# A change to a kernel

A Trainium2 kernel in raw Bass. Each change is traced through the code before it is run; then its result is given, and at the end why.

## The inputs

From the reference program:

~~~python
D_MODEL = 1024
BATCH = 1
SEQ = 128
DEPTH = 2
DEC_BATCH = 1
DEC_SEQ = 512
PAST_LEN = 128
GRID_W = 64
HEAD_DIM = 64
MLA_HEADS = 8
MLA_Q_LORA = 256
MLA_KV_LORA = 128
MLA_NOPE = 64
MLA_ROPE = 32
MLA_V = 64
SWA_HEADS = 4
SWA_KV_HEADS = 2
SWA_GROUP = SWA_HEADS // SWA_KV_HEADS
SWA_WINDOW = 128
SWA_BLOCK = 128
NA_HEADS = 4
NA_KH_MAX = 8
NA_KW = 16
N_GROUPS = 4
EXPERTS_PER_GROUP = 4
N_EXPERTS = N_GROUPS * EXPERTS_PER_GROUP
EXPERT_FF = 256
TOP_K = 2
N_MOD = 6
Q_BLOCK = 128
ROPE_THETA = 10000.0
EPS = 1e-6
MASK_VALUE = -1e30
MLA_SCALE = (MLA_NOPE + MLA_ROPE) ** -0.5
HEAD_SCALE = HEAD_DIM ** -0.5
MIX_WIDTH = MLA_HEADS * MLA_V + SWA_HEADS * HEAD_DIM + NA_HEADS * HEAD_DIM
IN_SWA = (SWA_HEADS + 2 * SWA_KV_HEADS) * HEAD_DIM
IN_NA = 3 * NA_HEADS * HEAD_DIM
D_IN = MLA_Q_LORA + MLA_KV_LORA + MLA_ROPE + IN_SWA + IN_NA
kernel_name = 'hybrid_dit_mla_swa_na_hmoe_step'
~~~

The reference program's inputs, by name, type and shape:

~~~text
x_prompt: float32 [1, 128, 1024]
x_sample: float32 [1, 512, 1024]
cache_mla_ckv: float32 [1, 2, 128, 128]
cache_mla_kpe: float32 [1, 2, 128, 32]
cache_swa_k: float32 [1, 2, 128, 2, 64]
cache_swa_v: float32 [1, 2, 128, 2, 64]
cache_na_k: float32 [1, 2, 128, 4, 64]
cache_na_v: float32 [1, 2, 128, 4, 64]
c: float32 [1, 1024]
c_ctx: float32 [1024]
w_mod: float32 [2, 1024, 6144]
b_mod: float32 [2, 6144]
norm1: float32 [2, 1024]
norm2: float32 [2, 1024]
w_in: float32 [2, 1024, 1696]
g_qa: float32 [2, 256]
w_uq: float32 [2, 256, 768]
g_kva: float32 [2, 128]
w_ukv: float32 [2, 128, 1024]
swa_sink: float32 [2, 4]
na_rpb: float32 [2, 4, 15, 31]
w_out: float32 [2, 1024, 1024]
w_router_grp: float32 [2, 1024, 4]
w_router_exp: float32 [2, 1024, 16]
w_gate: float32 [2, 16, 1024, 256]
w_up: float32 [2, 16, 1024, 256]
w_down: float32 [2, 16, 256, 1024]
norm_final: float32 [1024]
~~~

## The kernel

This version passes the check below. Parts that the changes do not touch are left out, as marked.

~~~python
from contextlib import ExitStack
import numpy as np
import concourse.bass as bass
from concourse import mybir
F32 = mybir.dt.float32
BF16 = mybir.dt.bfloat16
I32 = mybir.dt.int32
U32 = mybir.dt.uint32
ALU = mybir.AluOpType
ACT = mybir.ActivationFunctionType
AX = mybir.AxisListType
P = 128
D = 1024
KD = D // P
# ... lines 15 to 17 left out
TILES = 5
# ... lines 19 to 23 left out
NE = 16
# ... lines 25 to 30 left out
SLOTS = NE * ROOM
RW = 24
MLA_SCALE = float(QK) ** -0.5
HEAD_SCALE = 0.125
# ... lines 35 to 41 stand in the diff
CHUNKS = [(0, 416), (416, 384), (800, 512), (1312, 384)]
C_CQ, C_CKV, C_KPE, C_QS, C_KS, C_QN, C_KN = 0, 256, 384, 416, 672, 800, 1056
PW = 1312
RPB_ROW = 64
def h2_no(L, i):
    return TILES * L + i + 1
def norm_no(L, which, i):
    return TILES * (2 * L + (which - 1)) + i + 1
def ring_loads():
    out = []
    for L in range(DEPTH):
# ... lines 53 to 59 left out
class Lane:
    def __init__(self, full, free):
        self.full, self.free = full, free
        self.number, self.freed, self.jobs, self.frees = {}, {}, 0, 0
    def take(self, pe, key, frees=1):
        if self.frees:
            pe.wait_ge(self.free, self.frees)
        self.jobs += 1
        self.frees += frees
        self.number[key] = self.jobs
        self.freed[key] = self.frees
    def __getitem__(self, key):
        return self.number[key]
def program(nc, t_in, t_out):
    with ExitStack() as ctx:
# ... lines 75 to 82 left out
        slot = [ring[:, i * 4096:(i + 1) * 4096].rearrange("p (k n) -> p k n", k=8) for i in range(4)]
        big = sb("big", [P, 6144])
        hT = big[:, 0:5120].rearrange("p (t k n) -> p t k n", t=TILES, k=KD)
        x7 = big[:, 1024:6144].rearrange("p (t n) -> p t n", t=TILES)
        heads = big[:, 0:5120].rearrange("p (t n) -> p t n", t=TILES)
        hoT = big[:, 1024:6144].rearrange("p (t k n) -> p t k n", t=TILES, k=KD)
# ... lines 89 to 91 left out
        wr = sb("wr", [P, KD, RW])
# ... lines 93 to 98 left out
        modc2 = sb("modc2", [P, 2, 2, KD])
        bwr = sb("bwr", [P, 2, RW])
# ... lines 101 to 113 left out
        rsd = sb("rsd", [P, 32])
# ... lines 115 to 139 left out
        rt, o = place(o, 2, 384)
# ... lines 141 to 165 left out
        h2T, o = place(o, D)
# ... lines 167 to 177 left out
        rowG1, o = place(0, 2, D)
        xh, o = place(o, 512)
        r_lg, o = place(o, TILES, RW)
# ... lines 181 to 183 left out
        rowA2 = ring[:, 6144:8192].rearrange("p (a b) -> p a b", a=2)
        rowB2 = [wukv[:, :], wuq[:, :, :].rearrange("p a b -> p (a b)")[:, 0:D]]
# ... lines 186 to 219 left out
        ps = ctx.enter_context(nc.psum_tensor("ps", [P, 8, 512], F32))
        def two(b, n=1024):
            return ps[:, b:b + 2, :].rearrange("p a b -> p (a b)")[:, 0:n]
        S = [Lane(sem(f"s{i}_full"), sem(f"s{i}_free")) for i in range(2)]
        T = Lane(sem("t_full"), sem("t_free"))
        O = Lane(sem("o_full"), sem("o_free"))
        M = Lane(sem("m_full"), sem("m_free"))
# ... lines 227 to 229 left out
        slot_in = [sem(f"slot{i}_in") for i in range(4)]
# ... lines 231 to 235 left out
        sq_done, rs_done = sem("sq_done"), sem("rs_done")
        sq2_done, rs2_done = sem("sq2_done"), sem("rs2_done")
        mc2_done, bw_done = sem("mc2_done"), sem("bw_done")
        hA_done, h_done = sem("hA_done"), sem("h_done")
# ... lines 240 to 244 left out
        res_done, xs_out = sem("res_done"), sem("xs_out")
# ... lines 246 to 255 left out
              for L in range(DEPTH)]
        x7_in = [sem(f"x7{i}_in") for i in range(TILES)]
        y_in = [sem(f"y{i}_in") for i in range(TILES)]
        x7_out = [sem(f"x7{i}_out") for i in range(TILES)]
# ... lines 260 to 265 stand in the diff
            for e in range(a, b):
                eng.dma_start(slots[e * ROOM:(e + 1) * ROOM, :].rearrange("(p c) (a n) -> p (c a) n", p=P, n=256),
                              zeros[:, :].unsqueeze(1).broadcast_to([P, 4 * ROOM // P, 256])).then_inc(zero_out, 16)
        def then(eng, who, ins):
            steps[who] += 1
            ins.then_inc(step[who], 1)
            eng.wait_ge(step[who], steps[who])
# ... lines 273 to 280 left out
        def pair_list(phase):
            out = []
            if phase == 2:
                for c in range(2):
                    for t in range(4):
# ... lines 286 to 288 left out
                        out.append(dict(kind="swa", heads=(c, c + 2), t=t, c=c, chunk=4 + c, n=n,
                                        k=[(0, lo * P, (hi + 1) * P), ((n - 1) * P, 4 * P, 5 * P)],
                                        mask=[cst["swa"][:, m0:m0 + n * P]] * 2, v=[*range(lo, hi + 1), 4]))
                for c in range(2):
                    for t in range(4):
                        j0 = (7 - 2 * t) * 64
                        out.append(dict(kind="na", heads=(2 * c, 2 * c + 1), t=t, c=c, chunk=6 + c, n=5,
                                        k=[(0, 0, 512), (512, 512, 640)],
                                        mask=[bias[:, 2 * c + h, j0:j0 + 512] for h in range(2)], v=[*range(5)]))
                for c in range(2):
                    out.append(dict(kind="swa", heads=(c, c + 2), t=4, c=c, chunk=4 + c, n=1, k=[(0, 640, 768)],
                                    mask=[cst["swa"][:, P:2 * P]] * 2, v=[5]))
                for c in range(2):
                    out.append(dict(kind="ctx", heads=(2 * c, 2 * c + 1), t=4, c=c, chunk=6 + c, n=1, k=[(0, 640, 768)],
                                    mask=[cst["swa"][:, P:2 * P]] * 2, v=[5]))
            else:
                for t in ORDER:
                    for c in range(4):
                        keys = [(0, 640, 768)] if t == 4 else [(0, 0, 512), (512, 512, 640)]
                        out.append(dict(kind="mla", heads=(2 * c, 2 * c + 1), t=t, c=c, chunk=c, n=1 if t == 4 else 5,
                                        k=keys, v=[5] if t == 4 else [*range(5)]))
            return out
        PAIRS = {2: pair_list(2), 4: pair_list(4)}
# ... lines 312 to 318 stand in the diff
            if pr["kind"] == "mla":
                return qT[0:QK, pr["heads"][h], pr["t"] * P:(pr["t"] + 1) * P]
            q = qs if pr["kind"] == "swa" else qn
            return q[64 * h:64 * h + 64, pr["c"], pr["t"] * P:(pr["t"] + 1) * P]
        def keys(pr, h, lo, hi):
            if pr["kind"] == "mla":
                return kT[0:QK, pr["heads"][h], lo:hi]
# ... lines 326 to 328 left out
        def value_rows(pr, h, j):
            if pr["kind"] == "mla":
                return v_mla[:, j, pr["heads"][h] * 64:pr["heads"][h] * 64 + 64]
            at = 64 * h if pr["kind"] == "swa" else 128 + 64 * pr["heads"][h]
# ... lines 333 to 339 left out
        def _(pe):
            def transpose(out, in_):
                return pe.transpose(out, in_, ident)
            def mod_group(L, g, ks=range(KD)):
                first = (L, g) == (0, 0)
                if ks[0] == 0:
# ... lines 346 to 348 left out
                    M.take(pe, ("mod", L, g))
# ... lines 350 to 355 left out
                if ks[-1] == KD - 1:
                    mm.then_inc(M.full, 1)
            def mod_columns(L):
# ... lines 359 to 362 left out
                mm.then_inc(M.full, 1)
            def mod_columns2(L, g):
# ... lines 365 to 368 left out
                mm.then_inc(M.full, 1)
            def shift_logits(L):
                M.take(pe, ("bw", L))
                pe.wait_ge(mc2_done, 2 * (L + 1))
# ... lines 373 to 376 left out
                mm.then_inc(M.full, 1)
            def attention(L, phase):
                pairs = PAIRS[phase]
                base = PPL * L + PBASE[phase]
                def scores(p, halves):
# ... lines 382 to 384 left out
                    for n, (at, lo, hi) in enumerate(pr["k"]):
                        for h in halves:
                            mm = pe.matmul(two(2 * h)[:, at:at + hi - lo], queries(pr, h), keys(pr, h, lo, hi),
                                           start=(at % 512 == 0), stop=True, skip_group_check=True)
                            if n == len(pr["k"]) - 1:
                                mm.then_inc(S[h].full, 1)
                def turn(p, h):
# ... lines 392 to 398 left out
                    mm.then_inc(T.full, 1)
                def values(p):
                    pr = pairs[p]
                    O.take(pe, ("o", L, phase, p))
                    pe.wait_ge(T.free, T.freed[("p", L, phase, p, 1)])
# ... lines 404 to 408 left out
                    mm.then_inc(O.full, 1)
                for s in range(STEPS[phase]):
# ... lines 411 to 438 left out
                    if phase == 4:
                        if s == 1:
                            shift_logits(L)
# ... lines 442 to 455 stand in the diff
                        pe.matmul(ps[:, 6, 0:NE], ones, r_sum[:, i - 1, :] if i else cst["first"],
                                  start=False, stop=True, skip_group_check=True).then_inc(O.full, 1)
                        if i == TILES - 1:
                            O.take(pe, ("total", L))
                            pe.wait_ge(sum_done, TILES * (L + 1))
                            pe.matmul(ps[:, 6, 0:NE], ones, r_sum[:, i, :], start=True, stop=True,
                                      skip_group_check=True).then_inc(O.full, 1)
# ... lines 463 to 488 stand in the diff
                for k in range(KD):
                    mm = transpose(ps[:, 4 + k // 4, (k % 4) * P:(k % 4 + 1) * P], y1[:, i % 2, k * P:(k + 1) * P])
                mm.then_inc(T.full, 1)
# ... lines 492 to 497 left out
            for L in range(DEPTH):
                def turn_context():
                    T.take(pe, ("xp", L, 5), frees=2)
# ... lines 501 to 503 left out
                    transpose(ps[:, 5, 0:P], ck[:, 160:288]).then_inc(T.full, 1)
                    O.take(pe, ("xn", L, 5))
                    transpose(ps[:, 6, 0:P], ck[:, 288:416])
                    transpose(ps[:, 6, P:2 * P], ck[:, 416:544]).then_inc(O.full, 1)
                def turn_proj(i):
                    q = proj[:, i % 2, :]
                    T.take(pe, ("xp", L, i), frees=2)
# ... lines 511 to 516 left out
                    mm.then_inc(T.full, 1)
                    O.take(pe, ("xn", L, i))
                    pe.wait_ge(S[1].free, S[1].freed[("in", L, i)])
                    for n, at in enumerate((C_QN, C_QN + P, C_KN, C_KN + P)):
                        mm = transpose(ps[:, 6, n * P:(n + 1) * P], q[:, at:at + P])
                    mm.then_inc(O.full, 1)
                if L > 0:
                    turn_entry(L, 0)
                for s in range(TILES + 1):
                    if s < TILES:
                        pe.wait_ge(T.free, T.freed[("h", L, s)])
                        for half in range(2):
# ... lines 529 to 535 left out
                            mm.then_inc(S[half].full, 1)
# ... lines 537 to 546 left out
                def uq(i):
# ... lines 548 to 553 left out
                    mm.then_inc(T.full, 1)
                def qturn(i):
# ... lines 556 to 560 left out
                    mm.then_inc(S[i % 2].full, 1)
                for i in range(TILES + 1):
# ... lines 563 to 570 left out
                    lane, b = ((O, 6), (M, 7))[i % 2]
# ... lines 572 to 670 left out
        def _(sp):
            sp.dma_start(cc[:, 0, :], t_in["c"].rearrange("a (p k) -> (a p) k", k=KD)).then_inc(c_in, 16)
            sp.dma_start(cc[:, 1, :], t_in["c_ctx"].rearrange("(p k) -> p k", k=KD)).then_inc(c_in, 16)
            def mod_load(L, g, chunks=range(4)):
                w_mod = t_in["w_mod"][L].rearrange("(p k) n -> p k n", k=KD)
                for i in chunks:
                    n = 4 * g + i
                    sp.dma_start(slot[i], w_mod[:, :, n * 512:(n + 1) * 512]).then_inc(slot_in[i], 16)
            def small_loads(L):
                sp.dma_start(wuq[:, :, :], t_in["w_uq"][L].rearrange("(k p) n -> p k n", p=P)).then_inc(small_in, 16)
                sp.dma_start(wukv[:, :], t_in["w_ukv"][L]).then_inc(small_in, 16)
                sp.dma_start(wr[:, :, :], t_in["w_r"][L].rearrange("(k p) n -> p k n", p=P)).then_inc(small_in, 16)
            def in_load(L, c):
                at, w = CHUNKS[c]
                w_in = t_in["w_in"][L].rearrange("(k p) n -> p k n", p=P)
                sp.dma_start(slot[c][:, :, 0:w], w_in[:, :, at:at + w]).then_inc(slot_in[c], 16)
# ... lines 687 to 690 left out
            for half in range(2):
                ks = slice(4 * half, 4 * half + 4)
                for i in range(4):
                    sp.dma_start(slot0[i][:, ks, :], w_mod[:, ks, i * 512:(i + 1) * 512]).then_inc(mod0_in[half], 16)
# ... lines 695 to 707 left out
            for L in range(DEPTH):
                w_out = t_in["w_out"][L].rearrange("(k p) n -> p k n", p=P)
                sp.wait_ge(post_done, TILES * L + 1)
                sp.wait_ge(S[1].free, S[1].freed[("in", L, 0)])
# ... lines 712 to 715 left out
                sp.wait_ge(T.full, T[("h", L, TILES - 1)])
                sp.dma_start(bias, t_in["rpb"][L]).then_inc(rpb_in, 16)
                for half in range(2):
                    sp.wait_ge(S[half].full, S[half][("in", L, TILES - 1)])
                    mod_load(L, 1, (2 * half, 2 * half + 1))
                pass_by("sp")
                sp.wait_ge(M.full, M[("mod", L, 1)])
                mod_load(L, 2)
                sp.wait_ge(M.full, M[("mod", L, 2)])
# ... lines 725 to 730 left out
                def half_up_load(e, q, n):
                    w = ("w_gate", "w_up")[n]
                    sp.dma_start(w_gu[q][:, n], t_in[w][L][e].rearrange("(p k) n -> p k n", k=KD)).then_inc(ew_in[q], 16)
                def up_load(e, q):
                    for n in range(2):
                        half_up_load(e, q, n)
                def down_load(e, q):
                    sp.dma_start(w_dn[q], t_in["w_down"][L][e].rearrange("(p k) n -> p k n", k=2)).then_inc(ew_in[q], 16)
                def out_load():
                    for n in range(2):
                        sp.dma_start(slot[2 + n], w_out[:, :, n * 512:(n + 1) * 512]).then_inc(slot_in[2 + n], 16)
# ... lines 742 to 747 stand in the diff
                def row_load(dst, vec, kind):
                    sp.dma_start(dst, mods[kind:kind + 1, vec * D:(vec + 1) * D].broadcast_to([P, D])).then_inc(rows_in, 16)
                for kind in (1, 0):
                    row_load(rowG1[:, kind, :], 2, kind)
# ... lines 752 to 759 stand in the diff
                    for half in range(2):
                        n = 2 * (TILES * L + i) + half
# ... lines 762 to 781 stand in the diff
                for e in range(2, 4):
                    sp.wait_ge(e_xT, E0 + e - 1)
                    sp.dma_start(xg[:, e % 2, :], slots[e * ROOM:e * ROOM + P, :]).then_inc(xg_in[e % 2], 16)
                with sp.Fori(1, NE // 4) as quad:
# ... lines 786 to 827 left out
        def _(act):
            def attention(L, phase):
                pairs = PAIRS[phase]
                base = PPL * L + PBASE[phase]
                def exps(p, h):
# ... lines 833 to 837 left out
                    if phase == 4 and p >= DEEP:
                        act.wait_ge(T.full, T[("p", L, phase, p - DEEP, h)])
# ... lines 840 to 843 left out
                    else:
                        act.activation(buf[:, 0:w], two(2 * h, w), ACT.Exp, bias=stat["nm"][:, col], scale=1.0,
                                       accum_out=stat["sm"][:, col]).then_inc(S[h].free, 1)
                def copy(p, h):
                    n = pairs[p]["n"]
                    a, d = split(phase, n)
                    act.wait_ge(T.full, T[("p", L, phase, p, h)])
                    if p >= 2:
                        act.wait_ge(O.full, O[("o", L, phase, p - 2)])
                    act.activation(pt[phase][p % 2][h][:, 0:a * P], two(4, a * P), ACT.Copy).then_inc(T.free, 1)
                def outputs(p):
                    pr = pairs[p]
                    act.wait_ge(O.full, O[("o", L, phase, p)])
                    act.activation(hoT[:, AT[pr["t"]], pr["chunk"], :], ps[:, 6, 0:P], ACT.Copy).then_inc(O.free, 1)
                for s in range(STEPS[phase]):
# ... lines 859 to 873 left out
                        outputs(s - 4)
                    if phase == 4:
                        beside(L, s)
# ... lines 877 to 892 stand in the diff
                        act.wait_ge(res_done, 2 * (TILES * L + i) + half + 1)
                        then(act, "act", act.activation(junk4.bitcast(BF16)[:, 0:512],
                                                        heads[:, i, half * 512:(half + 1) * 512], ACT.Square, scale=D ** -0.5,
# ... lines 896 to 901 stand in the diff
            act.activation(sc[:, :, 1:2], cc[:, 1, :].unsqueeze(2), ACT.Silu).then_inc(sc_set, 1)
            j7 = junk7.bitcast(BF16)
            def square(L, i):
# ... lines 905 to 908 left out
                if i:
                    act.wait_ge(sq_done, norm_no(L, 1, i - 1))
                act.activation(j7, x7[:, i, :], ACT.Square, scale=D ** -0.5, accum_out=ssq[:, i:i + 1]).then_inc(sq_done, 1)
            def prepare(L, i):
                square(L, i)
                if L > 0:
                    t = ORDER[i]
                    act.dma_start(xbuf[t * P:(t + 1) * P, :], x7[:, i, :]).then_inc(x7_out[i], 16)
            def h_evict(L, i):
                act.wait_ge(T.full, T[("h", L, i)])
                act.wait_ge(mc_done, L + 1)
                if i:
                    if L > 0:
                        act.wait_ge(x7_out[i - 1], 16 * L)
                    act.wait_ge(hA_done, norm_no(L, 1, i))
                kind = int(ORDER[i] == 4)
                for k in range(4):
                    cp = act.activation(hT[:, i, k, :], ps[:, 4, k * P:(k + 1) * P], ACT.Identity,
                                        bias=modc[:, kind, 0, k:k + 1], scale=modc[:, kind, 1, k:k + 1])
                cp.then_inc(T.free, 1)
            junk = junk1.bitcast(BF16)
            for L in range(DEPTH):
# ... lines 931 to 933 left out
                for s in range(TILES + 1):
# ... lines 935 to 937 left out
                    if s < TILES:
# ... lines 939 to 942 left out
                        act.wait_ge(S[0].free, S[0].freed[("in", L, i)])
# ... lines 944 to 951 left out
                        act.wait_ge(S[1].full, S[1][("in", L, i)])
                        if i >= 2:
                            act.wait_ge(O.full, O[("xn", L, i - 2)])
# ... lines 955 to 957 left out
                        act.activation(v_loc[:, kv, :], ps[:, 3, 0:384], ACT.Copy).then_inc(S[1].free, 1)
                    if s >= 1:
                        for i in ([5, 0] if s == 1 else [s - 1]):
                            kv = 4 if i == 5 else (5 if ORDER[i] == 4 else ORDER[i])
                            k0 = kv * P
                            act.wait_ge(T.full, T[("xp", L, i)])
# ... lines 964 to 969 left out
                            act.activation(kpeT[0:ROPE, k0:k0 + P], ps[0:ROPE, 4, 384:512], ACT.Copy).then_inc(T.free, 1)
                            act.wait_ge(O.full, O[("xn", L, i)])
# ... lines 972 to 975 left out
                            act.activation(knT[:, :, k0:k0 + P], kn.rearrange("p (k n) -> p k n", k=2),
                                           ACT.Copy).then_inc(O.free, 1)
# ... lines 978 to 1068 left out
        def _(pool):
# ... lines 1070 to 1087 left out
            pool.sem_inc(sc_set, 1)
# ... lines 1089 to 1100 left out
            for L in range(DEPTH):
# ... lines 1102 to 1106 left out
                if L == 0:
                    pool.wait_ge(M.full, M[("mc", 0)])
# ... lines 1109 to 1116 left out
                for i in range(TILES):
                    if L > 0 and i + 2 < TILES:
                        pool.wait_ge(T.full, T[("h", L, i)])
# ... lines 1120 to 1127 left out
                for p, pr in enumerate(PAIRS[2]):
                    if pr["kind"] == "swa":
                        at = pr["n"] * P
                        for h in range(2):
                            if p >= DEEP:
                                pool.wait_ge(T.full, T[("p", L, 2, p - DEEP, h)])
                            pool.tensor_copy(pb2[:, p % DEEP, h, at:at + 1],
                                             sink[:, pr["heads"][h]:pr["heads"][h] + 1]).then_inc(sink_set, 1)
                    if 2 <= p < 6:
# ... lines 1137 to 1139 left out
                        pool.tensor_tensor(bh, bh, mad, ALU.add).then_inc(bias_done, 1)
# ... lines 1141 to 1145 left out
                def entry2(i):
                    pool.wait_ge(sq_done, norm_no(L, 2, i))
                    then(pool, "pool", pool.tensor_tensor(ssq[:, i:i + 1], ssq[:, i:i + 1], ssq[:, 18 + i:19 + i], ALU.add))
                    rstd(i).then_inc(rs_done, 1)
                def first_weights():
                    pool.wait_ge(T.full, T[("p", L, 4, len(PAIRS[4]) - 1, 1)])
# ... lines 1152 to 1154 left out
                def scatter(i):
                    t = ORDER[i]
                    pool.wait_ge(h_done, h2_no(L, i))
                    pool.wait_ge(idx_done, TILES * L + i + 1)
                    for j in range(2):
# ... lines 1160 to 1172 stand in the diff
                else:
                    pool.dma_start(nrm[:, :], t_in["norm_final"].unsqueeze(0).broadcast_to([P, D])).then_inc(nrm_in, 16)
                with pool.Fori(0, NE // 2) as pair:
                    for j in range(2):
# ... lines 1177 to 1198 left out
        def _(dve):
            TT, TS, STT = dve.tensor_tensor, dve.tensor_scalar, dve.scalar_tensor_tensor
            def mod_rows(L, g):
                dve.wait_ge(M.full, M[("mod", L, g)])
                dve.wait_ge(bmod_in, 192 if L == 0 else 192 * L + (64 if g == 0 else 192))
                TT(mrow[:, g, :], ps[:, 7, :], mrow[:, g, :], ALU.add).then_inc(mods_done, 1)
                dve.wait_ge(mods_done, 3 * L + g + 1)
                dve.sem_inc(M.free, 1)
            def mod_columns(L):
                dve.wait_ge(M.full, M[("mc", L)])
# ... lines 1209 to 1213 left out
                dve.sem_inc(M.free, 1)
                STT(modc[:, :, 1, :], modc[:, :, 1, :], 1.0, n1c[:, L:L + 1, :].broadcast_to([P, 2, KD]), ALU.add,
                    ALU.mult).then_inc(mc_done, 1)
            def mod_columns2(L, g):
                dve.wait_ge(M.full, M[("mc2", L, g)])
# ... lines 1219 to 1223 left out
                dve.sem_inc(M.free, 1)
                if g == 1:
                    dve.sem_inc(mc2_done, 1)
                else:
                    dve.wait_ge(n2_in, 16)
                    STT(modc2[:, :, 1, :], modc2[:, :, 1, :], 1.0, n2c[:, L:L + 1, :].broadcast_to([P, 2, KD]), ALU.add,
                        ALU.mult).then_inc(mc2_done, 1)
            def shift_logits(L):
                dve.wait_ge(M.full, M[("bw", L)])
                then(dve, "dve", TT(bwr[:, :, :], ps[:, 7, 0:2 * RW].rearrange("p (a b) -> p a b", a=2),
                                    cst["pad"].unsqueeze(1).broadcast_to([P, 2, RW]), ALU.add))
                dve.sem_inc(M.free, 1)
# ... lines 1236 to 1242 left out
            def add_x(L, i, b):
                dve.wait_ge(x7_in[i], 16 * (L + 2))
                TT(x7[:, i, :], x7[:, i, :], b, ALU.add).then_inc(comb_done, 1)
# ... lines 1246 to 1249 left out
            def h_scale(L, i):
                dve.wait_ge(rs_done, norm_no(L, 1, i))
                if i >= 2:
                    dve.wait_ge(T.full, T[("h", L, i - 2)])
                TS(y1[:, i % 2, :], x7[:, i, :], rsd[:, i:i + 1], None, ALU.mult).then_inc(hA_done, 1)
            def h_evict(L, i):
# ... lines 1256 to 1260 left out
                for k in range(4, KD):
                    cp = TS(hT[:, i, k, :], ps[:, 5, (k - 4) * P:(k - 3) * P], modc[:, kind, 1, k:k + 1],
# ... lines 1263 to 1280 left out
            def attention(L, phase):
                pairs = PAIRS[phase]
                base = PPL * L + PBASE[phase]
                def maximum(p, h):
                    pr, w, col = pairs[p], pairs[p]["n"] * P, column(p, h)
                    dve.wait_ge(S[h].full, S[h][("s", L, phase, p)])
# ... lines 1287 to 1291 left out
                    if p >= DEEP:
                        dve.wait_ge(T.full, T[("p", L, phase, p - DEEP, h)])
# ... lines 1294 to 1296 left out
                    if pr["kind"] == "na":
                        dve.wait_ge(bias_done, 4 * L + pr["heads"][h] + 1)
# ... lines 1299 to 1302 left out
                    dve.sem_inc(S[h].free, 1)
                    dve.sem_inc(nmax_done, 1)
                def copy(p, h):
                    a, d = split(phase, pairs[p]["n"])
                    if d:
                        dve.wait_ge(T.full, T[("p", L, phase, p, h)])
                        if p >= 2:
                            dve.wait_ge(O.full, O[("o", L, phase, p - 2)])
                        dve.tensor_copy(pt[phase][p % 2][h][:, a * P:(a + d) * P], ps[:, 5, 0:d * P]).then_inc(T.free, 1)
                def normalise(p):
# ... lines 1313 to 1315 left out
                    else:
                        for h in range(2):
                            dve.wait_ge(S[h].free, S[h].freed[("s", L, phase, p)])
                    two_cols = slice(2 * (p % 4), 2 * (p % 4) + 2)
                    then(dve, "dve", dve.reciprocal(stat["ri"][:, two_cols], stat["sm"][:, two_cols]))
                    for h in range(2):
                        buf = pb[phase][:, p % DEEP, h, 0:w]
                        TS(buf, buf, stat["ri"][:, column(p, h)], None, ALU.mult).then_inc(pn_done, 1)
                for s in range(STEPS[phase] + 1):
# ... lines 1325 to 1349 left out
            def projected(L, s):
                for i in range(TILES):
                    t, n = ORDER[i], s - PROJ[i]
# ... lines 1353 to 1375 stand in the diff
            def pick(L, i):
                t = ORDER[i]
                groups, experts = r_lg[:, t, 0:8], r_lg[:, t, 8:RW]
                go(dve.max(r_g8[:, t, :], groups))
                go(dve.max_index(gi, r_g8[:, t, :], groups))
                go(dve.tensor_copy(r_ix[:, 0:1], gi[:, 0:1]))
                go(TS(r_me, cst["group"], r_ix[:, 0:1], NEG, ALU.not_equal, ALU.mult))
                go(TT(r_me, r_me, experts, ALU.add))
                go(dve.max(r_e8[:, t, :], r_me))
                go(dve.max_index(ei, r_e8[:, t, :], r_me))
                go(dve.tensor_copy(r_ix[:, 1:3], ei[:, 0:2]))
                go(TS(r_oh[:, 0, :], cst["expert"], r_ix[:, 1:2], None, ALU.is_equal))
                if i:
                    dve.wait_ge(O.full, O[("pos", L, i - 1)])
                elif L:
                    dve.wait_ge(O.full, O[("total", L - 1)])
                go(STT(r_T, cst["expert"], r_ix[:, 2:3], r_oh[:, 0, :], ALU.is_equal, ALU.add))
                dve.sem_inc(pick_done, 1)
                TS(r_oh[:, 1, :], cst["expert"], r_ix[:, 2:3], None, ALU.is_equal)
                go(TT(r_sum[:, i, :], r_sum[:, i - 1, :] if i else cst["first"], r_T, ALU.add))
                dve.sem_inc(sum_done, 1)
            def place_rows(L, i):
                t = ORDER[i]
                dve.wait_ge(O.full, O[("pos", L, i)])
                for j in range(2):
                    last = dve.tensor_tensor_reduce((r_me, r_pp)[j], ps[:, 6, 0:NE], r_oh[:, j, :], 1.0, 0.0, ALU.mult, ALU.add,
                                                    r_s[:, j:j + 1])
                go(last)
                dve.sem_inc(O.free, 1)
                dve.tensor_copy(sidx.rearrange("p (j t) -> p t j", j=2)[:, t, :], r_s).then_inc(idx_done, 1)
            def beside(L, s):
                if s == PROJ[0] - 1:
                    dve.wait_ge(rows_in, 96 * (L + 1))
                    dve.wait_ge(nrm_in, 16 * (L + 1))
                    then(dve, "dve", STT(rowA2, rowA2, 1.0, nrm[:, :].unsqueeze(1).broadcast_to([P, 2, D]), ALU.add, ALU.mult))
                for i in range(TILES):
                    t, n = ORDER[i], s - PROJ[i]
                    kind = int(t == 4)
                    if n in (OUT, OUT + 1):
                        half = n - OUT
# ... lines 1416 to 1431 stand in the diff
            dve.wait_ge(half_set, 2)
            for L in range(DEPTH):
                if L > 0:
# ... lines 1435 to 1447 left out
                TS(sink[:, :], sink[:, :], -1.0, None, ALU.mult)
                for s in range(TILES + 1):
                    if s < TILES:
                        i = s
                        q = proj[:, i % 2, :]
                        dve.wait_ge(S[0].full, S[0][("in", L, i)])
                        if i >= 2:
                            dve.wait_ge(T.full, T[("xp", L, i - 2)])
# ... lines 1456 to 1458 left out
                        dve.tensor_copy(q[:, 416:800], ps[:, 1, 0:384]).then_inc(S[0].free, 1)
                        dve.wait_ge(S[0].free, S[0].freed[("in", L, i)])
# ... lines 1461 to 1471 left out
                        STT(q[:, C_CKV:C_CKV + 128], q[:, C_CKV:C_CKV + 128], rsd[:, a + 1:a + 2], gkva[:, :],
                            ALU.mult, ALU.mult).then_inc(post_done, 1)
                    if s >= 1:
                        for i in ([5, 0] if s == 1 else [s - 1]):
                            kv = 4 if i == 5 else (5 if ORDER[i] == 4 else ORDER[i])
                            dve.wait_ge(T.full, T[("xp", L, i)])
# ... lines 1478 to 1482 left out
                            dve.tensor_copy(ksT[:, kv * P:(kv + 1) * P], ks).then_inc(T.free, 1)
# ... lines 1484 to 1490 left out
                for i in range(TILES + 1):
                    if i in (0, 2):
                        dve.wait_ge(S[0].full, S[0][("uk", L, i)])
                        dve.tensor_copy(kT[0:64, 2 * i, :], two(0, 768)[0:64])
                        dve.tensor_copy(kT[0:64, 2 * i + 1, :], two(0, 768)[64:128]).then_inc(S[0].free, 1)
                    if i % 2 == 1:
                        dve.wait_ge(M.full, M[("uv", L, i)])
                        dve.tensor_copy(v_mla[:, i, :], ps[:, 7, :]).then_inc(M.free, 1)
                    if i < TILES:
                        dve.wait_ge(T.free, T.freed[("uq", L, i)])
                        t = ORDER[i]
                        if t == 4:
                            dve.sem_inc(q_done, 1)
# ... lines 1504 to 1621 left out
def constants():
# ... lines 1623 to 1629 left out
    before = np.where(key >= query, 0, far)
    after = np.where(key <= query, 0, far)
# ... lines 1632 to 1646 left out
    for dim in (32, 64):
        half = dim // 4
# ... lines 1649 to 1701 left out
~~~

## The check

Each version is built for the chip and then run in the instruction-level simulator with its race detector on. The run must end, and the outputs must be finite and agree with the reference within bounds. A version can fail by a data race, a semaphore race, a deadlock, NaN or inf, wrong values, a read of memory that it has not written, or a refusal by the build. The simulator fills memory that was never written with NaN and refuses most reads of bytes that still belong to an earlier tile. The race detector takes semaphore waits and drains, with what follows from them, as order. Queue order serves between TensorE's matmuls and transposes, except in the row-tile case below; on another engine it does not order a compute instruction's write after an earlier compute instruction's read, whatever the distance. It also counts as data races, when nothing orders them, two engines on one PSUM bank and 32-partition quadrant, reads included; two matmuls from different row tiles of one tiling mode into one bank and quadrant; and two Pool instructions in which different Q7 cores both read or both write the same 16 partitions, the cores being counted from each operand's start partition. A wait on an engine's compute instruction covers its earlier compute instructions. Most reads of SBUF or PSUM bytes last written under another tensor's name are refused, padding included.

## Change 1, to the kernel above

~~~diff
--- before.py
+++ after.py
@@ -35,7 +35,13 @@
 NEG = -3.0e38
 PROJ = [4 * i + 8 for i in range(TILES)]
 DEEP = 4
-OUT, TURN, NORM, ROUTE, POS = 0, 2, 3, 4, 6
+LAST = TILES - 1
+OUT = 0
+TURN0 = [2, 2, 2, 2, 1]
+TURN1 = [3, 3, 3, 3, 2]
+ROUTE = [4, 4, 4, 4, 3]
+POS = [6, 6, 6, 6, 4]
+PLACE = [6, 6, 6, 7, 4]
 ORDER = [4, 0, 1, 2, 3]
 AT = [ORDER.index(t) for t in range(TILES)]
 MOD_AT = (5, 11, 18)
@@ -260,6 +266,12 @@
         comb_done, fin_sq, fin_rs, fin_done = (sem(n) for n in ("comb_done", "fin_sq", "fin_rs", "fin_done"))
         step = {n: sem("step_" + n) for n in ("dve", "act", "pool")}
         steps = {n: 0 for n in step}
+        def out_bank(i, half):
+            return (S[0], 0) if (i, half) == (LAST, 1) else (M, 7)
+        def turn_bank(i, half):
+            return (S[1], 2) if (i, half) == (LAST, 0) else (M, 7)
+        def route_bank(i):
+            return (T, 4) if i == LAST else (O, 6)
         def h2_rows(i):
             return heads[:, i, :] if i < TILES - 1 else big[:, 5120:6144]
         def zero_fill(eng, a, b):
@@ -312,7 +324,7 @@
         SINKS = sum(2 * (pr["kind"] == "swa") for pr in PAIRS[2])
         PBASE = {2: 0, 4: 2 * len(PAIRS[2])}
         PPL = 2 * (len(PAIRS[2]) + len(PAIRS[4]))
-        STEPS = {2: len(PAIRS[2]) + 4, 4: PROJ[-1] + POS + 2}
+        STEPS = {2: len(PAIRS[2]) + 4, 4: PROJ[-1] + POS[LAST] + 2}
         pb = {2: pb2, 4: pb4}
         pt = {2: pt2, 4: pt4}
         def queries(pr, h):
@@ -442,14 +454,14 @@
                         beside(L, s)
             def ranks(L, s):
                 for i in range(TILES):
-                    if s - PROJ[i] == ROUTE:
+                    if s - PROJ[i] == ROUTE[i] and i < LAST:
                         O.take(pe, ("rt", L, i))
                         pe.wait_ge(M.free, M.freed[("h2", L, i, 1)])
                         for k in range(KD):
                             mm = pe.matmul(ps[:, 6, 0:RW], h2T[:, k * P:(k + 1) * P], wr[:, k, :],
                                            start=(k == 0), stop=(k == KD - 1))
                         mm.then_inc(O.full, 1)
-                    if s - PROJ[i] == POS:
+                    if s - PROJ[i] == POS[i]:
                         O.take(pe, ("pos", L, i))
                         pe.wait_ge(pick_done, TILES * L + i + 1)
                         pe.matmul(ps[:, 6, 0:NE], upper, r_T, start=True, stop=False, skip_group_check=True)
@@ -463,26 +475,40 @@
             def beside(L, s):
                 for i in range(TILES):
                     t, n = ORDER[i], s - PROJ[i]
-                    if n in (TURN, TURN + 1):
-                        half = n - TURN
-                        M.take(pe, ("h2", L, i, half))
+                    if n == ROUTE[i] - 1 and i == LAST:
+                        T.take(pe, ("rt", L, i))
+                        pe.wait_ge(S[1].free, S[1].freed[("h2", L, i, 0)])
+                        for k in range(4):
+                            pe.matmul(ps[:, 4, 0:RW], h2T[:, k * P:(k + 1) * P], wr[:, k, :], start=(k == 0), stop=False)
+                    for half in range(2):
+                        if n != (TURN0, TURN1)[half][i]:
+                            continue
+                        lane, b = turn_bank(i, half)
+                        lane.take(pe, ("h2", L, i, half))
                         pe.wait_ge(res_done, 2 * (TILES * L + i) + half + 1)
                         for k in range(4):
-                            mm = transpose(ps[:, 7, k * P:(k + 1) * P],
+                            mm = transpose(ps[:, b, k * P:(k + 1) * P],
                                            heads[:, i, (4 * half + k) * P:(4 * half + k + 1) * P])
-                        mm.then_inc(M.full, 1)
+                        mm.then_inc(lane.full, 1)
                     if n in (OUT, OUT + 1):
                         half = n - OUT
-                        M.take(pe, ("out", L, i, half))
+                        lane, b = out_bank(i, half)
+                        lane.take(pe, ("out", L, i, half))
                         if i == 0:
                             pe.wait_ge(slot_in[2 + half], slot_no(2 + half, ("out", L)))
                         last = 4 * i + 3
                         assert PAIRS[4][last]["t"] == t
                         pe.wait_ge(O.free, O.freed[("o", L, 4, last)])
                         for k in range(KD):
-                            mm = pe.matmul(ps[:, 7, :], hoT[:, i, k, :], slot[2 + half][:, k, :],
+                            mm = pe.matmul(ps[:, b, :], hoT[:, i, k, :], slot[2 + half][:, k, :],
                                            start=(k == 0), stop=(k == KD - 1))
-                        mm.then_inc(M.full, 1)
+                        mm.then_inc(lane.full, 1)
+                    if n == ROUTE[i] and i == LAST:
+                        pe.wait_ge(M.free, M.freed[("h2", L, i, 1)])
+                        for k in range(4, KD):
+                            mm = pe.matmul(ps[:, 4, 0:RW], h2T[:, k * P:(k + 1) * P], wr[:, k, :],
+                                           start=False, stop=(k == KD - 1))
+                        mm.then_inc(T.full, 1)
             def turn_entry(L, i):
                 T.take(pe, ("h", L, i), frees=2)
                 pe.wait_ge(hA_done, norm_no(L, 1, i))
@@ -742,6 +768,8 @@
                 if L < DEPTH - 1:
                     sp.wait_ge(M.full, M[("mod", L + 1, 0)])
                 out_load()
+                if L == 0:
+                    zero_fill(sp, 8, NE)
                 pass_by("sp")
                 sp.wait_ge(mods_out, 32 * (L + 1))
                 meet(sp, "sp")
@@ -752,8 +780,6 @@
                     row_load(rowB2[kind], 3, kind)
                 for kind in (1, 0):
                     row_load(rowA2[:, kind, :], 4, kind)
-                if L == 0:
-                    zero_fill(sp, 8, NE)
                 src = t_in["x0"] if L == 0 else xbuf
                 for i in range(TILES):
                     t = ORDER[i]
@@ -762,20 +788,21 @@
                         if i or half:
                             sp.wait_ge(res_done, n)
                         sp.dma_start(xh, src[t * P:(t + 1) * P, half * 512:(half + 1) * 512]).then_inc(xh_in, 16)
+                    if i == LAST:
+                        sp.wait_ge(M.full, M[("out", L, i, 0)])
+                        half_up_load(1, 1, 1)
+                        down_load(1, 1)
+                        sp.wait_ge(S[0].full, S[0][("out", L, i, 1)])
+                        up_load(2, 2)
+                        down_load(2, 2)
                     sp.wait_ge(res_done, 2 * (TILES * L + i + 1))
                     sp.dma_start(xbuf[t * P:(t + 1) * P, :], heads[:, i, :]).then_inc(xs_out, 16)
-                sp.wait_ge(M.full, M[("out", L, TILES - 1, 1)])
-                half_up_load(1, 1, 1)
-                down_load(1, 1)
-                sp.wait_ge(hA_done, norm_no(L, 2, TILES - 1))
+                sp.wait_ge(hA_done, norm_no(L, 2, LAST))
                 half_up_load(1, 1, 0)
-                half_up_load(2, 2, 0)
                 E0 = NE * L
                 sp.wait_ge(scat_out, 160 * (L + 1))
                 for e in range(2):
                     sp.dma_start(xg[:, e, :], slots[e * ROOM:e * ROOM + P, :]).then_inc(xg_in[e], 16)
-                half_up_load(2, 2, 1)
-                down_load(2, 2)
                 sp.wait_ge(O.full, O[("total", L)])
                 up_load(3, 3)
                 down_load(3, 3)
@@ -877,16 +904,6 @@
             def beside(L, s):
                 for i in range(TILES):
                     n = s - PROJ[i]
-                    if n == TURN:
-                        kind = int(ORDER[i] == 4)
-                        act.wait_ge(M.full, M[("h2", L, i, 0)])
-                        act.wait_ge(mc2_done, 2 * (L + 1))
-                        if i:
-                            act.wait_ge(O.full, O[("rt", L, i - 1)])
-                        for k in range(4):
-                            cp = act.activation(h2T[:, k * P:(k + 1) * P], ps[:, 7, k * P:(k + 1) * P], ACT.Copy,
-                                                scale=modc2[:, kind, 1, k:k + 1])
-                        cp.then_inc(M.free, 1)
                     if n in (OUT + 2, OUT + 3):
                         half = n - OUT - 2
                         at = 18 * half + i
@@ -896,6 +913,17 @@
                                                         accum_out=ssq[:, at:at + 1]))
                         if half:
                             act.sem_inc(sq_done, 1)
+                    if n == TURN0[i]:
+                        kind = int(ORDER[i] == 4)
+                        lane, b = turn_bank(i, 0)
+                        act.wait_ge(lane.full, lane[("h2", L, i, 0)])
+                        act.wait_ge(mc2_done, 2 * (L + 1))
+                        if i:
+                            act.wait_ge(O.full, O[("rt", L, i - 1)])
+                        for k in range(4):
+                            cp = act.activation(h2T[:, k * P:(k + 1) * P], ps[:, b, k * P:(k + 1) * P], ACT.Copy,
+                                                scale=modc2[:, kind, 1, k:k + 1])
+                        cp.then_inc(lane.free, 1)
             act.wait_ge(c_in, 32)
             act.wait_ge(zero_set, 2)
             act.activation(sc[:, :, 0:1], cc[:, 0, :].unsqueeze(2), ACT.Silu).then_inc(sc_set, 1)
@@ -1160,13 +1188,17 @@
                         at = j * TILES + t
                         pool.indirect_dma_start(slots, bass.IndirectOffsetOnAxis(ap=sidx[:, at:at + 1], axis=0),
                                                 h2_rows(i), None).then_inc(scat_out, 16)
-                for i in range(TILES):
-                    if i == TILES - 2:
+                for i in range(LAST):
+                    if i == LAST - 1:
                         first_weights()
-                    entry2(i)
+                        entry2(i)
+                        entry2(i + 1)
+                    else:
+                        entry2(i)
                     if L == 0 and i == 0:
                         pool.wait_ge(zero_out, 16 * NE)
                     scatter(i)
+                scatter(LAST)
                 E0 = NE * L
                 if L < DEPTH - 1:
                     vector_loads(L + 1)
@@ -1353,23 +1385,26 @@
                     if n in (OUT, OUT + 1):
                         half = n - OUT
                         cols = slice(half * 512, (half + 1) * 512)
-                        dve.wait_ge(M.full, M[("out", L, i, half)])
-                        then(dve, "dve", TT(heads[:, i, cols], ps[:, 7, :], rowG1[:, int(t == 4), cols], ALU.mult))
-                        dve.sem_inc(M.free, 1)
-                    if n == TURN + 1:
+                        lane, b = out_bank(i, half)
+                        dve.wait_ge(lane.full, lane[("out", L, i, half)])
+                        then(dve, "dve", TT(heads[:, i, cols], ps[:, b, :], rowG1[:, int(t == 4), cols], ALU.mult))
+                        dve.sem_inc(lane.free, 1)
+                    if n == TURN1[i]:
                         dve.wait_ge(M.full, M[("h2", L, i, 1)])
                         TT(h2T[:, 512:1024].rearrange("p (k n) -> p k n", k=4), ps[:, 7, :].rearrange("p (k n) -> p k n", k=4),
                            modc2[:, int(t == 4), 1, 4:8].unsqueeze(2).broadcast_to([P, 4, P]), ALU.mult).then_inc(M.free, 1)
             def ranked(L, s):
                 for i in range(TILES):
                     t, n = ORDER[i], s - PROJ[i]
-                    if n == ROUTE:
-                        dve.wait_ge(O.full, O[("rt", L, i)])
-                        STT(r_lg[:, t, :], ps[:, 6, 0:RW], rsd[:, i:i + 1], bwr[:, int(t == 4), :], ALU.mult,
+                    if n == ROUTE[i]:
+                        lane, b = route_bank(i)
+                        dve.wait_ge(lane.full, lane[("rt", L, i)])
+                        dve.wait_ge(rs_done, norm_no(L, 2, i))
+                        STT(r_lg[:, t, :], ps[:, b, 0:RW], rsd[:, i:i + 1], bwr[:, int(t == 4), :], ALU.mult,
                             ALU.add).then_inc(lg_done, 1)
                         dve.wait_ge(lg_done, TILES * L + i + 1)
-                        dve.sem_inc(O.free, 1)
-                    if n == POS:
+                        dve.sem_inc(lane.free, 1)
+                    if n == PLACE[i]:
                         place_rows(L, i)
             def go(ins):
                 then(dve, "dve", ins)
@@ -1416,16 +1451,14 @@
                         cols = slice(half * 512, (half + 1) * 512)
                         dve.wait_ge(xh_in, 16 * (2 * (TILES * L + i) + half + 1))
                         TT(heads[:, i, cols], heads[:, i, cols], xh, ALU.add).then_inc(res_done, 1)
-                    if n == NORM:
-                        dve.wait_ge(rs_done, norm_no(L, 2, i))
-                        if i < TILES - 1:
+                    if n == TURN1[i]:
+                        if i < LAST:
                             dve.wait_ge(xs_out, 16 * (TILES * L + i + 1))
-                        STT(h2_rows(i), heads[:, i, :], rsd[:, i:i + 1], rowA2[:, kind, :],
-                            ALU.mult, ALU.mult).then_inc(hA_done, 1)
+                        TT(h2_rows(i), heads[:, i, :], rowA2[:, kind, :], ALU.mult).then_inc(hA_done, 1)
+                    if n == ROUTE[i]:
+                        pick(L, i)
                         dve.wait_ge(hA_done, norm_no(L, 2, i))
-                        TT(h2_rows(i), h2_rows(i), rowB2[kind], ALU.add).then_inc(h_done, 1)
-                    if n == ROUTE:
-                        pick(L, i)
+                        STT(h2_rows(i), h2_rows(i), rsd[:, i:i + 1], rowB2[kind], ALU.mult, ALU.add).then_inc(h_done, 1)
             dve.wait_ge(const_in, 16)
             c32, s32 = (cst[n].rearrange("p (t d) -> p t d", t=4) for n in ("cos32", "sin32"))
             c64, s64 = (cst[n].rearrange("p (t d) -> p t d", t=4) for n in ("cos64", "sin64"))
~~~

### Trace

1. Hunks in order.
- Constants: per-tile `TURN0`, `TURN1`, `ROUTE`, `POS`, `PLACE`. `NORM` goes. `PROJ` is 8, 12, 16, 20, 24.
- Bank helpers: out(4,1) goes to S[0] bank 0, h2(4,0) to S[1] bank 2, rt(4) to T bank 4.
- `STEPS[4]` goes from 32 to 24+4+2 = 30.
- PE `ranks` and `beside`: rt(4) is split in two around h2(4,1).
- SP: `zero_fill` moves earlier, as do the weight loads for q 1 and 2.
- ACT `beside`: the first-half h2T eviction moves after the Square block.
- Pool: entry2(3) and entry2(4) run before scatter(3).
- DVE `projected`/`ranked`: new lanes, and a wait on `rs_done` at ROUTE.
- DVE `beside`: the multiply by `rowA2` no longer uses `rsd` and loses its `rs_done` wait. `rsd` and `rowB2` are applied at ROUTE.

2. Step bounds. The last PE work is POS[4], inside range(30). ACT's last is Square half 1 of tile 4 at s=27. DVE's last is place_rows(4), inside range(31). These close on `STEPS[4]`.

3. Last tile on PE.
- s=24: out(4,0) in bank 7.
- s=25: h2(4,0) waits `res_done` 10L+9, made by DVE from out(4,0), and goes to bank 2. out(4,1) then goes to bank 0.
- s=26: rt(4) first half waits `S[1].freed[("h2",L,4,0)]`, which ACT supplies at s=25. h2(4,1) follows in bank 7 after `res_done` 10L+10.
- s=27: four matmuls with `start=False` finish the group in bank 4.

Can anything clear that bank's written-bits between? The transposes at 26 are in bank 7 and pos(3) is in bank 6, so no. `T.full` rises once for the job and DVE frees it once with `sem_inc(lane.free, 1)`. `S[0]` is freed by DVE and `S[1]` by ACT, once each, matching the default `frees=1`. The counts close.

4. h2T reuse for tile 4. ACT waits `O.full` for rt(3) before writing columns 0:512. DVE already waited for rt(3) in `ranked` at s=24 before writing 512:1024 at s=26. This closes.

5. r_oh. place_rows(3) at 27 reads it and pick(4) at 27 rewrites it. `pick` reads the `r_lg` that `ranked` makes for the same ROUTE number, so `ranked` of one number comes before `beside` of that number. The `go` waits in place_rows finish its reads first. pos(4) on PE waits `pick_done` 5L+5 and `O.free` from place_rows(3). This closes.

6. Pool order. Does entry2(4) before scatter(3) deadlock? entry2(4) needs ACT's squares of tile 4, which need `res_done` from DVE s=25. DVE s=24 needs only `rs_done` of tile 3, given by entry2(3). scatter(2), ahead of it, needs place_rows(2) at s=22. There is no cycle. Could scratch in `rstd` be rewritten too early by entry2(4)? Its `sq_done` wait follows DVE s=25, which follows DVE's wait for rs_done(3) at s=24, so entry2(3) has completed.

7. DVE scaling. The new block is:
`if n == TURN1[i]:` / `if i < LAST: dve.wait_ge(xs_out, ...)` / `TT(h2_rows(i), heads[:, i, :], rowA2[:, kind, :], ALU.mult)`.
For i<4, `h2_rows(i)` is `heads[:, i, :]`, so this is an in-place overwrite of all 1024 columns. Who still reads the old bytes?
- The SP store to `xbuf`: closed by `xs_out`.
- PE transposes of both halves: half 1 is covered by `dve.wait_ge(M.full, M[("h2", L, i, 1)])` in `projected`, and PE order covers half 0.
- ACT Square of half 0 at n=2: it is now before the ACT eviction at n=2, whose `M.free` gates h2(i,1). It is ordered through the `then` wait.
- ACT Square of half 1, at n=3: it reads `heads[:, i, 512:1024]` after only `act.wait_ge(res_done, ...)`. It comes after the n=2 eviction, so the `M.free` chain says nothing about it.

The old code waited `rs_done` before this write. `rs_done` follows `sq_done`, which ACT raises after half 1. That wait now stands only at ROUTE, n=4.

8. Could another wait restore the order? Take tile 3, s=23.
- PE's h2(3,1) waits `M.free` from ACT's s=22 eviction and `res_done` from DVE. Neither covers ACT's s=23 square.
- `xs_out` follows SP's `res_done` wait and the store only.
- ACT's `outputs(19)` at s=23 is before `beside` in that step, so `O.free` does not cover the square either.
- The last exponentials belong to pair 19, before this square, so waits on `S[h].free` do not cover it.

9. The DVE step loop, lines 1325 to 1349, is left out and runs `STEPS + 1` times. Might `beside(23)` be one step late and run after `ranked(24)`, whose `rs_done` wait would cover the square? Then `beside(27)`, holding pick(4), would run after `ranked(28)`, holding place_rows(4). place_rows(4) waits for pos(4), which waits for pick(4)'s `pick_done`, and that would deadlock. So a schedule that runs at all has `beside(23)` before `ranked(24)`, and the printed rs wait comes too late. The race stays open: ACT reads `heads[:, 3, 512:1024]` while DVE may write it.

10. Later ROUTE step: the STT in place waits `hA_done` for its read-after-write and has ordinary SBUF operands. `r_lg` reads `rsd` after `rs_done`. Algebraically (heads·A)·rsd+B equals the old result. No value fault if ordering held.

11. SP. up_load(2,2) now waits out(4,1), and half_up_load(1,1,1) waits out(4,0). The w_gu and w_dn placements are left out, so their overlap with live bytes cannot be judged. The same holds for `zeros` in the earlier `zero_fill`. `xh` loads still wait `res_done`.

12. Weighing. Lanes, banks, counts and the Pool order close. The removed `rs_done` wait leaves a write after a read across two engines, ACT Square half 1 against DVE's in-place multiply. It is first met in layer 0, for tile 3 at the latest, with attention waits possibly hiding it for earlier tiles. The Trainium skill's architecture overview says engines synchronise only through semaphores, and none stands between these two. A wrong sum of squares is possible as well, but the detector would report the race first. The forecast is a data race.

Verdict before the run: it fails with a data race (chance of passing: 10 in 100).

### Result

The version failed with a data race.

~~~text
RaceCondition: Single-core race (core 0)
WRITE(big) without proper synchronization with prior op READ(big) which is Activation instruction #322, but this WRITE is only synchronized with Activation instructions through #320.
Prior Instruction I-6326 : ACT Activation wait:S[res_done]>=8 out=[dt.bfloat16@arena_set+41472:[[42368, 128], [1, 512]], dt.float32@ssq_set+21:[[32, 128], [1, 1]]] in=[dt.float32@big_set+3584:[[6144, 128], [1, 512]], 0, 0.03125, 0] func=ActivationFunctionType.Square  update:S[step_act]++1
Current Instruction I-9299 : DVE TensorTensor wait:S[xs_out]>=64 out=[dt.float32@big_set+3072:[[6144, 128], [1, 1024]]] in=[dt.float32@big_set+3072:[[6144, 128], [1, 1024]], dt.float32@ring_set+6144:[[16384, 128], [1, 1024]]] op=AluOpType.mult  update:S[hA_done]++1
~~~

## Trying a fix

Step 7 found this fault. ACT #322 is its Square of half 1: `S[res_done]>=8` and `big_set+3584` make it tile 3, layer 0. The DVE multiply, waiting `S[xs_out]>=64`, rewrites `big_set+3072` onward, ordered only through ACT #320. For tiles 0 to 3, DVE needs `sq_done` before that write.

~~~diff
--- before.py
+++ after.py
@@ -1455,4 +1455,5 @@
                         if i < LAST:
                             dve.wait_ge(xs_out, 16 * (TILES * L + i + 1))
+                            dve.wait_ge(sq_done, norm_no(L, 2, i))
                         TT(h2_rows(i), heads[:, i, :], rowA2[:, kind, :], ALU.mult).then_inc(hA_done, 1)
                     if n == ROUTE[i]:
~~~

ACT raises `sq_done` only after `then` has waited for the half 1 Square, so the new wait orders that read before the in-place write. The passing kernel waited at the same step for `rs_done`, which itself needed `sq_done`, so a new deadlock is unlikely. Tile 4 writes elsewhere and gains no wait. The main risk is a hidden second fault in the earlier `up_load(2, 2)`, `down_load(2, 2)` or `zero_fill`, whose placements are left out. Chance of passing: 77 in 100.

The patched version passed the check.

The run confirms that the wait on `sq_done` cures the race and that no second fault shows in the check; the patched version was not run on a chip. With the added order, tile 3 gives up the overlap of ACT's half 1 Square with the in-place multiply. The bank moves, Pool order and early SP loads stay, though no run tested those hunks alone.

## Why change 1 failed

The message reports the missing order between ACT and DVE, and the Trainium skill's architecture overview gives the rule: engines synchronise only through semaphores. Before the change, `dve.wait_ge(rs_done, norm_no(L, 2, i))` stood before the first write to `h2_rows(i)`, and Pool raises `rs_done` only after its wait for `sq_done`.

A chip has the hazard too, since a late Square would sum scaled values. The wait for the store may hide it in a given run, but it does not order the Square (not run).

The trace in hindsight. The forecast was right, with the real cause. Step 7 decided it, and step 8 excluded the other waits for tile 3, the tile in the message.

Step 9 inferred the order of the DVE step loop, whose lines 1325 to 1349 are left out; the message agrees, since the write is unordered with the Square. Step 8's remarks on ACT `outputs` and exponentials also rest partly on left-out loop lines. The patched version keeps the bank moves, the split `rt` group, the Pool order and the earlier SP loads, so the simulator accepts together what steps 3 to 6 closed and step 11 left open. The trace named no second fault, and none showed.

To carry over. When a scale factor is deferred so that an in-place multiply no longer waits for the statistic, list every other-engine reader of the overwritten bytes that the removed wait also covered, and check the last tile that is overwritten in place, where attention waits may no longer add order. Here that is tile 3, since `h2_rows(4)` is `big[:, 5120:6144]` and not `heads[:, 4, :]`.
